# A change to a kernel

A Trainium2 kernel in raw Bass. Each change is traced through the code before it is run; then its result is given, and at the end why.

## The inputs

From the reference program:

~~~python
D_MODEL = 1024
BATCH = 1
SEQ = 128
DEPTH = 4
DEC_BATCH = 1
DEC_SEQ = 512
PAST_LEN = 128
GRID_W = 64
N_MIXERS = 3
N_HEADS = 16
N_KV_HEADS = 4
HEAD_DIM = D_MODEL // N_HEADS
Q_PER_KV = N_HEADS // N_KV_HEADS
QKV_DIM = (N_HEADS + 2 * N_KV_HEADS) * HEAD_DIM
WINDOW = 128
BLOCK = 128
ROPE_THETA = 10000.0
POOL_WINDOWS = (2, 4, 8, 16)
N_POOL_GROUPS = 4
POOL_GROUP_DIM = D_MODEL // N_POOL_GROUPS
N_FFT_GROUPS = 4
FFT_GROUP_DIM = D_MODEL // N_FFT_GROUPS
D_FF = ((8 * D_MODEL // 3 + 127) // 128) * 128
CONV_W = 3
EPS = 1e-6
NEG_INF = -1e30
N_ATTN_LAYERS = (DEPTH + 2) // 3
N_POOL_LAYERS = (DEPTH + 1) // 3
N_FFT_LAYERS = DEPTH // 3
kernel_name = 'hybrid_diffusion_prefix_trunk_step'
_drawn_inputs = setup_inputs
def setup_inputs(seed: int = 0) -> dict:
    key = jax.random.key(seed)
    ks = jax.random.split(key, 24)
    def nrm(k, shape, scale=1.0):
        return jax.random.normal(k, shape, jnp.float32) * scale
    cache_shape = (DEC_BATCH, N_ATTN_LAYERS, PAST_LEN, N_KV_HEADS, HEAD_DIM)
    return {
        'x_prompt': nrm(ks[0], (BATCH, SEQ, D_MODEL)),
        'x_sample': nrm(ks[1], (DEC_BATCH, DEC_SEQ, D_MODEL)),
        'cache_k': nrm(ks[2], cache_shape),
        'cache_v': nrm(ks[3], cache_shape),
        'c': nrm(ks[4], (DEC_BATCH, D_MODEL)),
        'c_ctx': nrm(ks[5], (D_MODEL,)),
        'norm_mix': 1.0 + nrm(ks[6], (DEPTH, D_MODEL), 0.1),
        'norm_ffn': 1.0 + nrm(ks[7], (DEPTH, D_MODEL), 0.1),
        'ada_w': nrm(ks[8], (DEPTH, D_MODEL, 6 * D_MODEL), 0.5 * D_MODEL ** -0.5),
        'ada_b': nrm(ks[9], (DEPTH, 6 * D_MODEL), 0.02),
        'attn_w_qkv': nrm(ks[10], (N_ATTN_LAYERS, D_MODEL, QKV_DIM), D_MODEL ** -0.5),
        'attn_q_norm': 1.0 + nrm(ks[11], (N_ATTN_LAYERS, HEAD_DIM), 0.1),
        'attn_k_norm': 1.0 + nrm(ks[12], (N_ATTN_LAYERS, HEAD_DIM), 0.1),
        'attn_sink': nrm(ks[13], (N_ATTN_LAYERS, N_HEADS)),
        'attn_w_o': nrm(ks[14], (N_ATTN_LAYERS, N_HEADS * HEAD_DIM, D_MODEL), (N_HEADS * HEAD_DIM) ** -0.5),
        'pool_w': nrm(ks[15], (N_POOL_LAYERS, N_POOL_GROUPS, POOL_GROUP_DIM, POOL_GROUP_DIM), POOL_GROUP_DIM ** -0.5),
        'pool_scale': 1.0 + nrm(ks[16], (N_POOL_LAYERS, D_MODEL), 0.1),
        'fnet_w': nrm(ks[17], (N_FFT_LAYERS, D_MODEL, D_MODEL), D_MODEL ** -0.5),
        'ffn_w_in': nrm(ks[18], (DEPTH, D_MODEL, 2 * D_FF), D_MODEL ** -0.5),
        'ffn_conv_w': nrm(ks[19], (DEPTH, CONV_W, 2 * D_FF), CONV_W ** -0.5),
        'ffn_conv_b': nrm(ks[20], (DEPTH, 2 * D_FF), 0.02),
        'ffn_w_out': nrm(ks[21], (DEPTH, D_FF, D_MODEL), D_FF ** -0.5),
    }
def setup_inputs(seed=0):
    import zlib
    import numpy as np
    out = dict(_drawn_inputs(seed))
    spreads = {}
    factors = {'cache_k': 3.174, 'attn_q_norm': 8.0, 'attn_sink': 8.0, 'ffn_conv_b': 5.079}
    for name, (base, spread) in spreads.items():
        noise = np.random.default_rng([zlib.crc32(name.encode()), seed]).standard_normal(out[name].shape)
        drawn = base * np.exp(spread * noise) if base else spread * noise
        out[name] = __import__('jax').numpy.asarray(drawn.astype(out[name].dtype))
    for name, factor in factors.items():
        out[name] = (out[name] * factor).astype(out[name].dtype)
    return out
~~~

## The kernel

This version passes the check below. Parts that the changes do not touch are left out, as marked.

~~~python
from contextlib import ExitStack
import numpy as np
import concourse.bass as bass
from concourse import mybir
F32 = mybir.dt.float32
F32R = mybir.dt.float32r
ALU = mybir.AluOpType
ACT = mybir.ActivationFunctionType
P = 128
D = 1024
KT = D // P
LAT, CTX = 512, 128
LAT0, CTX0 = 1, 514
NT = 644
NH = NT // 2
DEPTH = 4
KINDS = ("attn", "pool", "fnet", "attn")
HD = 64
NHEADS = 16
FF = 2816
FT = FF // P
HALF = FT // 2
AW = 256
NCH = 6 * D // AW
CT = AW // P
EPS = 1e-6
NEG = -1e30
POOL_PAD = 8
POOL_W = 672
# ... lines 30 to 34 left out
SH0 = NT - 2
UNIT0 = [sum(MIX_UNITS[k] + FFN_UNITS for k in KINDS[:i]) for i in range(DEPTH + 1)]
SQ0 = [sum(2 * KT + (10 if k == "attn" else 0) for k in KINDS[:i]) for i in range(DEPTH)]
RMS0 = [sum(2 + (10 if k == "attn" else 0) for k in KINDS[:i]) for i in range(DEPTH)]
# ... lines 39 to 41 left out
        self.eng, self.sem, self.n, self.off = eng, sem, 0, 0
    def link(self, ins):
        self.n += 1
        ins.then_inc(self.sem, 1)
        self.eng.wait_ge(self.sem, self.n + self.off)
# ... lines 47 to 51 left out
def build(nc, t):
    with ExitStack() as ctx:
        def sb(name, shape, dt=F32, stack=None):
            return (stack or ctx).enter_context(nc.sbuf_tensor(name, shape, dt))
        def sem(name):
            return ctx.enter_context(nc.semaphore(name))
# ... lines 58 to 72 left out
        pool_gate = sb("pool_gate", [P, KT, 2])
        conv = sb("conv", [P, DEPTH * 2 * FT, 4])
# ... lines 75 to 91 stand in the diff
            gate_act = sb("gate_act", [P, NT], F32, a)
            prod = sb("prod", [P, NT], F32, a)
            scaled = [sb(f"scaled{s}", [P, NT], F32, a) for s in range(2)]
        tmp_store = sb("tmp_store", [P, 6 * (NT + 12)])
# ... lines 96 to 98 left out
        with ExitStack() as a:
            qkv = sb("qkv", [P, 12, NT], F32, a)
            v_tok = sb("v_tok", [P, 5, 256], F32, a)
            ck = sb("ck", [P, 2, P], F32, a)
            cv = sb("cv", [P, 256], F32, a)
            rope_cos = sb("rope_cos", [P, LAT], F32, a)
# ... lines 105 to 111 stand in the diff
        with ExitStack() as a:
# ... lines 113 to 122 left out
            tab_raw = sb("tab_raw", [P, 10, 512], F32, a)
# ... lines 124 to 130 stand in the diff
        raw_in = [sem(f"raw_in{s}") for s in range(2)]
# ... lines 132 to 135 left out
        setup_done = sem("setup_done")
        sq_made = sem("sq_made")
# ... lines 138 to 143 stand in the diff
        conv_init = sem("conv_init")
        rms_made = sem("rms_made")
        rstd_made = sem("rstd_made")
# ... lines 147 to 159 left out
        qk_ready = sem("qk_ready")
# ... lines 161 to 170 left out
        ol_made = sem("ol_made")
# ... lines 172 to 175 left out
        tabl_made = sem("tabl_made")
# ... lines 177 to 179 left out
        out_sent = sem("out_sent")
# ... lines 181 to 185 left out
        def rms_base(layer, second):
            return RMS0[layer] + (1 + (10 if KINDS[layer] == "attn" else 0) if second else 0)
# ... lines 188 to 191 left out
        def halves(ap):
            return ap.rearrange("p (a b) -> p a b", a=2)
# ... lines 194 to 196 left out
        for layer, kind in enumerate(KINDS):
# ... lines 198 to 205 left out
            for half in range(2):
                units += [(KT, t["w_in"], (2 * layer + half) * 2 * HALF + n) for n in range(2 * HALF)]
# ... lines 208 to 214 stand in the diff
        N_SETUP = 5 + 2 * len(PADS)
        STAGE_IN = (5, 6, 6, 11)
        TOKEN_BLOCKS = [LAT0 + P * n for n in range(LAT // P)] + [CTX0]
        KEYS = ((128, 384), (0, 384), (0, 384), (0, 256), (128, 256))
        BLOCKS = ((1, 2, 3), (0, 1, 2, 3), (0, 1, 2, 3), (0, 1, 3), (1,))
        WORK = [(nb, tile) for nb in range(5) for tile in range(KT)]
        block = ctx.enter_context(nc.Block())
        @block.sync
        def _(sp):
            def load_unit(u, par, k, src):
                if not isinstance(u, int) or u >= 2:
                    sp.wait_ge(lo_made, u - 1)
                sp.dma_start(w_raw[par][:, 0:k, :], src).then_inc(raw_in[par], 16)
# ... lines 228 to 231 left out
            def load_chunk(c, par, src):
                if not isinstance(c, int) or c >= 2:
                    sp.wait_ge(ada_mm, c - 1)
                sp.dma_start(ada_w[par][:], src).then_inc(ada_in[par], 16)
# ... lines 236 to 244 left out
            sp.dma_start(x[:], t["x"]).then_inc(x_in, 16)
            for c in range(2, FIRST_CHUNKS):
                load_chunk(c, c % 2, chunk_rows(c))
            for layer, kind in enumerate(KINDS):
                u0 = UNIT0[layer]
                if layer:
                    load_units(u0, 2)
                    sp.wait_ge(unit_done, u0)
                a = layer // 3
                if kind == "attn":
                    for dst, src in ((rope_cos[:], t["rope_cos"]), (rope_sin[:], t["rope_sin"]),
                                     (band[:], t["band"]), (ck[:], t["cache_k"][a]), (cv[:], t["cache_v"][a])):
                        sp.dma_start(dst, src).then_inc(stage_in, 16)
                elif kind == "pool":
                    sp.dma_start(inv_count[:], t["inv_count"]).then_inc(stage_in, 16)
                else:
                    for n in range(2):
                        sp.dma_start(tab_raw[:, 5 * n:5 * n + 5, :],
                                     t["dft"][5 * n:5 * n + 5].rearrange("k p c -> p k c")).then_inc(tab_in[n], 16)
                    sp.wait_ge(tabl_made, 1)
                    sp.dma_start(tab_raw[:, 0, :], t["dft"][10]).then_inc(tab_in[0], 16)
                for n in range(MIX_UNITS[kind]):
                    if n >= 2:
                        load_units(u0 + n, 1)
                    if layer == 0 and FIRST_CHUNKS + n < NCH:
                        load_chunk(FIRST_CHUNKS + n, n % 2, chunk_rows(FIRST_CHUNKS + n))
# ... lines 271 to 278 stand in the diff
                    c0 = NCH * (layer + 1) + half * NCH // 2
                    with sp.Fori(0, HALF // 2) as i:
# ... lines 281 to 293 left out
            for o in range(KT):
                wait_taken(sp, UNIT0[DEPTH] - KT + o)
                sp.dma_start(t["y"][:, o, :], x[:, o, :]).then_inc(out_sent, 16)
            sp.wait_ge(out_sent, 16 * (4 + KT))
        @block.gpsimd
        def _(pool):
            pool.memset(ones[:], 1.0).then_inc(setup_done, 1)
            pool.memset(eps[:], EPS).then_inc(setup_done, 1)
            pool.sem_inc(conv_done, 2)
            pool.sem_inc(prod_made, 1)
# ... lines 304 to 310 stand in the diff
            for layer in range(DEPTH):
                for second in (False, True):
                    m = 2 * layer + second
                    for kk in range(1, KT):
                        pool.wait_ge(sq_made, sq_base(layer, second) + kk + 1)
                        if kk > 1:
                            pool.wait_ge(sq_added, (KT - 1) * m + kk - 1)
# ... lines 318 to 328 stand in the diff
                    for n, (w, b) in enumerate(((w_hi, b_hi), (w_hi, b_lo), (w_lo, b_hi))):
                        for hf in range(2):
                            mm = pe.matmul(ps[:, 2 * par + hf, 0:NH], w[par][:, kk, :],
                                           b[:, hf * NH:(hf + 1) * NH],
                                           start=(kk == 0 and n == 0), stop=(kk == k - 1 and n == 2))
                mm.then_inc(unit_done, 1)
            def h_tiles(kk):
# ... lines 336 to 338 left out
            def unit_pair(u, layer, second):
# ... lines 340 to 343 left out
                for kk in range(KT):
                    pe.wait_ge(hl_made, KT * (2 * layer + second) + kk + 1)
                    for s in range(2):
                        for n, (w, b) in enumerate(((w_hi, h_hi), (w_hi, h_lo), (w_lo, h_hi))):
                            for hf in range(2):
                                mm = pe.matmul(ps[:, 2 * s + hf, 0:NH], w[s][:, kk, :],
                                               b[:, kk, hf * NH:(hf + 1) * NH],
                                               start=(kk == 0 and n == 0), stop=(kk == KT - 1 and n == 2))
                        if kk == KT - 1:
# ... lines 353 to 374 stand in the diff
                    pe.wait_ge(ada_row, c)
                for r in range(2):
                    for j in range(4):
                        mm = pe.matmul(ps[32 * j:32 * j + 32, ADA_ROWS, 0:AW], cond_act[:, 4 * r + j, :],
                                       ada_w[par][:, 4 * r + j, :], start=(r == 0), stop=(r == 1),
                                       skip_group_check=True)
                mm.then_inc(ada_mm, 1)
            def ada_turn(c):
# ... lines 383 to 388 left out
                mm.then_inc(ada_col, 1)
            pe.wait_ge(const_in, 16 * len(CONSTS))
            pe.wait_ge(setup_done, N_SETUP)
# ... lines 392 to 397 left out
            for layer, kind in enumerate(KINDS):
                u0 = UNIT0[layer]
                def first_layers_chunk(n):
# ... lines 401 to 403 left out
                    if layer == 0 and n and c - 1 < NCH:
# ... lines 405 to 434 stand in the diff
                        nb, tile = WORK[w - w0]
# ... lines 436 to 448 stand in the diff
                            mm.then_inc(s_done, 1)
                    def turn(w):
# ... lines 451 to 456 stand in the diff
                                mm = pe.transpose(ps[:, 4 + hd, b * P:(b + 1) * P],
                                                  prob[w % 2][hd][:, b * P:(b + 1) * P], ident[:])
                            mm.then_inc(t_done, 1)
                    def values(w):
                        nb, tile = WORK[w - w0]
                        ga = tile // 4
                        if w - w0 >= 2:
                            pe.wait_ge(ol_made, w - 1)
# ... lines 465 to 472 left out
                        mm.then_inc(o_done, 1)
# ... lines 474 to 480 left out
                    pe.wait_ge(ol_made, 40 * (a + 1))
# ... lines 482 to 487 left out
                elif kind == "pool":
                    for n in range(KT):
                        g = n // 2
                        def ready(kk):
                            pe.wait_ge(hl_made, KT * 2 * layer + 2 * g + kk + 1)
# ... lines 493 to 499 stand in the diff
                            if tb == 0:
                                pe.wait_ge(hl_made, KT * 2 * layer + 2 * g + 2)
                            if tb == 4:
                                pe.wait_ge(ftl_made, 7 * g + 1)
                            elif g:
                                pe.wait_ge(ftl_made, 7 * (g - 1) + (5 if tb == 0 else tb + 1))
                            at = TOKEN_BLOCKS[tb]
# ... lines 507 to 515 stand in the diff
                                pe.wait_ge(ftl_made, 7 * (g - 1) + 5 + c + 1)
                            for tb in range(5):
                                latent = tb < 4
                                out = ps[:, 2 * c, :] if latent else ps[:, 2 * c + 1, 0:CTX]
                                for part in range(2):
# ... lines 521 to 527 stand in the diff
                                                       stop=(tb in (3, 4) and part == 1 and n == 2))
                            mm.then_inc(ft_mm, 1)
# ... lines 530 to 533 left out
                for half in range(2):
                    ub = u0 + MIX_UNITS[kind] + half * (2 * HALF + KT)
                    c0 = NCH * (layer + 1) + half * NCH // 2
# ... lines 537 to 568 left out
        def _(act):
            def split_hi(u, par, k, turn):
                if not isinstance(u, int) or u >= 2:
                    act.wait_ge(unit_done, u - 1)
                act.wait_ge(raw_in[par], turn * 16 + 16)
                act.activation(w_hi[par][:, 0:k, :], w_raw[par][:, 0:k, :], ACT.Copy).then_inc(hi_made, 1)
# ... lines 575 to 577 left out
            def square_free(layer, second, kk):
                m = 2 * layer + second
# ... lines 580 to 586 stand in the diff
                    act.wait_ge(sq_added, (KT - 1) * m)
                    if second and KINDS[layer] == "attn":
                        act.wait_ge(heads_summed, 10 * (layer // 3 + 1))
            def square(kk, src):
                dst = sq_sum if kk == 0 else sq[kk % 2]
                act.activation(dst[:], src, ACT.Square).then_inc(sq_made, 1)
            def square_tile(layer, second, kk):
                if layer == 0 and not second:
                    act.wait_ge(x_in, 16)
                else:
# ... lines 597 to 608 stand in the diff
                shift = 24 if second else 0
                md = mods[layer % 2]
                if not explicit(layer, second):
                    act.wait_ge(gain_made, m + 1)
                    act.activation(h_hi[:, :, SH0:NT], md[:, shift:shift + KT, :], ACT.Copy)
                    for kk in range(KT):
                        for at, n, cnd in STREAMS:
# ... lines 616 to 624 stand in the diff
                    if pooling and kk >= 2:
                        act.wait_ge(pool_made, kk - 1)
                    for at, n, cnd in STREAMS:
# ... lines 628 to 647 left out
            act.wait_ge(setup_done, N_SETUP)
# ... lines 649 to 653 left out
            for layer, kind in enumerate(KINDS):
                u0 = UNIT0[layer]
                norm(layer, False)
# ... lines 657 to 678 stand in the diff
                        ga, r = tile // 4, tile % 4
                        lo, hi = KEYS[nb]
                        hi = 512 if nb < 4 else hi
                        for hd in range(2):
# ... lines 683 to 685 left out
                            act.activation(prob[w % 2][hd][:, lo:hi], prob[w % 2][hd][:, lo:hi], ACT.Exp,
                                           bias=st[:, 1:2], scale=HD ** -0.5, accum_out=st[:, 2:3])
                            act.activation(st[:, 3:4], sink[:, a, head:head + 1], ACT.Exp,
                                           bias=st[:, 1:2]).then_inc(exp_made, 1)
# ... lines 690 to 698 left out
                    def out_hi(w):
                        nb, tile = WORK[w - w0]
                        act.wait_ge(o_done, w + 1)
                        act.activation(h_hi[:, tile, TOKEN_BLOCKS[nb]:TOKEN_BLOCKS[nb] + P],
                                       ps[:, 6 + w % 2, 0:P], ACT.Copy).then_inc(oh_made, 1)
                    for w in range(w0, w0 + 42):
                        if w < w0 + 40:
                            exps(w)
                        if w - w0 >= 2:
                            out_hi(w - 2)
# ... lines 709 to 714 stand in the diff
                            act.activation(ab_hi[:, tb, :], ps[:, 4 + tb % 4, :], ACT.Copy).then_inc(fth_made, 1)
                        for c in range(2):
                            act.wait_ge(ft_mm, 7 * g + 5 + c + 1)
                            act.activation(h_hi[:, 2 * g + c, LAT0:LAT0 + LAT], ps[:, 2 * c, :], ACT.Copy)
# ... lines 719 to 724 left out
                def up_step(u, par, half_u, pair, v, k_next):
                    isint = isinstance(v, int)
                    split_hi(u + 2, par, k_next, half_u + 1)
                    act.wait_ge(taken[par], half_u + 1)
# ... lines 729 to 778 left out
        def _(dve):
# ... lines 780 to 787 left out
            def ada_copy(c):
# ... lines 789 to 791 left out
                dve.tensor_copy(ada_rows[:], ps[:, ADA_ROWS, 0:AW]).then_inc(ada_row, 1)
            def ada_add(c, layer, tile):
                dve.wait_ge(ada_col, c + 1)
                cols = ps[:, ADA_COLS, 0:2 * CT].rearrange("p (n c) -> p n c", c=2)
                if isinstance(tile, int):
                    sl = slice(tile, tile + CT)
                    dve.tensor_tensor(mods[layer % 2][:, sl, :], cols, ada_bias[:, layer, sl, :],
                                      ALU.add).then_inc(ada_done, 1)
# ... lines 800 to 805 stand in the diff
                base = KT * m
# ... lines 807 to 809 left out
                dve.scalar_tensor_tensor(gain_now[:], md[:, sc:sc + KT, :], 1.0,
                                         gains[:, layer, int(second), :, :], ALU.add, ALU.mult).then_inc(gain_made, 1)
# ... lines 812 to 817 left out
                if not explicit(layer, second):
                    for kk in range(KT):
                        dve.wait_ge(hh_made, base + kk + 1)
                        if kk == 0:
                            dve.tensor_tensor(h_lo[:, :, SH0:NT], md[:, shift:shift + KT, :],
                                              h_hi[:, :, SH0:NT].bitcast(F32), ALU.subtract)
                        for at, n, cnd in STREAMS:
                            op = dve.scalar_tensor_tensor(h_lo[:, kk, at:at + n], x[:, kk, at:at + n],
                                                          gain_now[:, kk, cnd:cnd + 1],
# ... lines 827 to 835 stand in the diff
                def scaled(kk):
# ... lines 837 to 893 left out
            def update(u, par, o, gate):
# ... lines 895 to 904 left out
                op.then_inc(taken[par], 1)
# ... lines 906 to 914 left out
            for layer, kind in enumerate(KINDS):
                u0 = UNIT0[layer]
                if kind == "pool":
                    dve.wait_ge(unit_done, u0)
                    for s in range(2):
# ... lines 920 to 969 stand in the diff
                        ga, r = tile // 4, tile % 4
                        lo, hi = KEYS[nb]
                        hi = 512 if nb < 4 else hi
                        if w - w0 >= 2:
                            dve.wait_ge(t_done, 2 * (w - 1))
                        for hd in range(2):
# ... lines 976 to 982 left out
                            dve.tensor_scalar(st[:, 1:2], st[:, 0:1], -(HD ** -0.5), neg_sink[:, a, head:head + 1],
                                              ALU.mult, ALU.min).then_inc(max_made, 1)
                    def normed(w):
# ... lines 986 to 992 left out
                        for hd in range(2):
                            dve.tensor_scalar(prob[w % 2][hd][:, lo:hi], prob[w % 2][hd][:, lo:hi],
                                              st[:, hd, 5:6], None, ALU.mult).then_inc(p_ready, 1)
# ... lines 996 to 1096 left out
def shape_constants():
# ... lines 1098 to 1109 left out
    inv = np.zeros((4, POOL_W - 2 * POOL_PAD), f)
    for g, w in enumerate(WINDOWS):
        for n, at in ((LAT, POOL_LAT), (CTX, POOL_CTX)):
            tt = np.arange(n)
            count = np.clip(tt + w - w // 2, 0, n) - np.clip(tt - w // 2, 0, n)
# ... lines 1115 to 1125 stand in the diff
    pick = np.zeros((P, 2), f)
    for j in range(4):
        pick[32 * j, 0] = pick[32 * j + 1, 1] = 1.0
# ... lines 1129 to 1135 stand in the diff
        out = np.zeros((P, KT, NT), np.float32)
        for rows, at in ((lat, LAT0), (ctx_rows, CTX0)):
            out[:, :, at:at + len(rows)] = rows.T.reshape(KT, P, len(rows)).transpose(1, 0, 2)
# ... lines 1139 to 1151 left out
    cond[:, :, 0] = i["c"][0].reshape(KT, P).T
# ... lines 1153 to 1159 stand in the diff
    conv = column(conv)[:, :, :, pairs].transpose(0, 1, 3, 2).reshape(P, DEPTH * 2 * FT, 4)
    head_gain = np.stack([np.tile(i["attn_q_norm"], (1, 2)), np.tile(i["attn_k_norm"], (1, 2))], -1)
    ck = i["cache_k"][0].reshape(2, P, 2, P).transpose(0, 3, 2, 1)
# ... lines 1163 to 1198 left out
~~~

## The check

Each version is built for the chip and then run in the instruction-level simulator with its race detector on. The run must end, and the outputs must be finite and agree with the reference within bounds. A version can fail by a data race, a semaphore race, a deadlock, NaN or inf, wrong values, a read of memory that it has not written, or a refusal by the build. The simulator fills memory that was never written with NaN and refuses most reads of bytes that still belong to an earlier tile.

## Change 1, to the kernel above

~~~diff
--- before.py
+++ after.py
@@ -75,17 +75,20 @@
         head_gain = sb("head_gain", [P, 2, 2])
         sink = sb("sink", [P, 2, NHEADS])
         neg_sink = sb("neg_sink", [P, 2, NHEADS])
-        ones = sb("ones", [P, P])
-        ones_head = sb("ones_head", [P, P])
+        ones = sb("ones", [P, 1])
+        two_heads = sb("two_heads", [P, 2])
         ident = sb("ident", [P, P])
         pick = sb("pick", [P, 2])
         eps = sb("eps", [P, 1])
         u_pad = [sb(f"u_pad{s}", [P, NT + 2]) for s in range(2)]
         rstd = sb("rstd", [P, NT])
+        rms = sb("rms", [P, 5, 2])
+        inv_rms = sb("inv_rms", [P, 5, 2])
         with ExitStack() as a:
             sq = [sb(f"sq{s}", [P, NT], F32, a) for s in range(2)]
             sq_sum = sb("sq_sum", [P, NT], F32, a)
-            rms = sb("rms", [P, NT], F32, a)
+            inv_wide = sb("inv_wide", [P, 5, P], F32, a)
+            sb("unused", [P, NT - 5 * P], F32, a)
             xn = [sb(f"xn{s}", [P, NT], F32, a) for s in range(2)]
         with ExitStack() as a:
             conv_out = [sb(f"conv_out{s}", [P, NT], F32, a) for s in range(2)]
@@ -105,7 +108,6 @@
             rope_sin = sb("rope_sin", [P, LAT], F32, a)
             band = sb("band", [P, 512], F32, a)
             swapped = sb("swapped", [P, LAT], F32, a)
-            head_rstd = sb("head_rstd", [P, NT], F32, a)
             prob = [[sb(f"prob{s}{hd}", [P, 512], F32, a) for hd in range(2)] for s in range(2)]
             probT = [[sb(f"probT{s}{hd}", [P, 512], F32, a) for hd in range(2)] for s in range(2)]
             stat = sb("stat", [P, 2, 2, 8], F32, a)
@@ -124,7 +126,9 @@
         stage_store = sb("stage_store", [P, 64 * 256 + 64])
         assert stage_store is not None and tmp_store is not None
         ps = ctx.enter_context(nc.psum_tensor("ps", [P, 8, 512], F32))
-        SSQ, ADA_ROWS, ADA_COLS = 4, 6, 7
+        INV_LAT, INV_CTX, ADA_ROWS, ADA_COLS = 4, 5, 6, 7
+        SUMS = slice(256, 266)
+        Q0, K0, V0 = 4, 2, 0
         const_in = sem("const_in")
         x_in = sem("x_in")
         stage_in = sem("stage_in")
@@ -138,6 +142,10 @@
         sq_added = sem("sq_added")
         sum_done = sem("sum_done")
         heads_summed = sem("heads_summed")
+        inv_made = sem("inv_made")
+        inv_small = sem("inv_small")
+        inv_turned = sem("inv_turned")
+        qk_normed = sem("qk_normed")
         gain_made = sem("gain_made")
         qkv_out = sem("qkv_out")
         u_padded = sem("u_padded")
@@ -208,7 +216,7 @@
                 units += [(HALF, t["w_out"], (2 * layer + half) * KT + n) for n in range(KT)]
         assert len(units) == UNIT0[DEPTH]
         CONSTS = ((cond, "cond"), (ada_bias, "ada_bias"), (gains, "gains"), (pool_scale, "pool_scale"),
-                  (pick, "pick"), (ones_head, "ones_head"), (ident, "ident"), (conv, "conv"),
+                  (pick, "pick"), (two_heads, "two_heads"), (ident, "ident"), (conv, "conv"),
                   (head_gain, "head_gain"), (sink, "sink"))
         JOINED = ((LAT0, CTX0 - LAT0, 0), (CTX0, CTX, 1))
         PADS = ((0, LAT0), (LAT0 + LAT, 1), (CTX0 + CTX, NT - CTX0 - CTX))
@@ -271,8 +279,8 @@
                 if kind == "attn":
                     sp.wait_ge(qk_ready, 10 * (a + 1))
                     sp.wait_ge(qkv_out, 12 * (a + 1))
-                    sp.dma_start(t["new_k"][a], qkv[:, 8:10, CTX0:CTX0 + CTX]).then_inc(out_sent, 16)
-                    sp.dma_start(t["new_v"][a], qkv[:, 10:12, CTX0:CTX0 + CTX]).then_inc(out_sent, 16)
+                    sp.dma_start(t["new_k"][a], qkv[:, K0:K0 + 2, CTX0:CTX0 + CTX]).then_inc(out_sent, 16)
+                    sp.dma_start(t["new_v"][a], qkv[:, V0:V0 + 2, CTX0:CTX0 + CTX]).then_inc(out_sent, 16)
                 for half in range(2):
                     ub = u0 + MIX_UNITS[kind] + half * (2 * HALF + KT)
                     up_row = (2 * layer + half) * 2 * HALF
@@ -304,7 +312,7 @@
             pool.sem_inc(fl_made, 1)
             for s in range(2):
                 pool.memset(u_pad[s][:], 0.0).then_inc(setup_done, 1)
-            pool.memset(rstd[:, SH0:NT], 1.0).then_inc(setup_done, 1)
+            pool.memset(rstd[:], 1.0).then_inc(setup_done, 1)
             for hx in (h_hi, h_lo):
                 for a0, n in PADS:
                     pool.memset(hx[:, :, a0:a0 + n].bitcast(F32), 0.0).then_inc(setup_done, 1)
@@ -318,11 +326,13 @@
                         pool.tensor_tensor(sq_sum[:], sq_sum[:], sq[kk % 2][:], ALU.add).then_inc(sq_added, 1)
         @block.tensor
         def _(pe):
-            def unit(u, par, k, rhs, ready=None, prior=None):
+            def unit(u, par, k, rhs, ready=None, prior=None, middle=None):
                 pe.wait_ge(lo_made, u + 1)
                 if prior is None or not isinstance(prior, int) or prior > 0:
                     pe.wait_ge(taken[par], prior)
                 for kk in range(k):
+                    if middle and kk == k // 2:
+                        middle()
                     if ready:
                         ready(kk)
                     b_hi, b_lo = rhs(kk)
@@ -353,22 +363,36 @@
                             mm.then_inc(unit_done, 1)
                     if kk == KT // 2:
                         sum_squares(layer, second)
+                turn_back(rms_base(layer, second))
+            def block_sums(src, sel, cols):
+                for tb in range(5):
+                    at = TOKEN_BLOCKS[tb]
+                    c0 = SUMS.start + 2 * tb
+                    mm = pe.matmul(ps[:, INV_CTX, c0:c0 + cols], src[:, at:at + P], sel, start=True, stop=True)
+                return mm
+            def turn_back(r):
+                pe.wait_ge(inv_made, r + 1)
+                for tb in range(5):
+                    out = ps[:, INV_LAT, tb * P:(tb + 1) * P] if tb < 4 else ps[:, INV_CTX, 0:P]
+                    mm = pe.transpose(out, inv_wide[:, tb, :], ident[:])
+                mm.then_inc(inv_turned, 1)
             def sum_squares(layer, second):
                 m = 2 * layer + second
                 pe.wait_ge(sq_added, (KT - 1) * (m + 1))
                 if m:
-                    pe.wait_ge(rms_made, rms_base(layer, second))
-                for hf in range(2):
-                    mm = pe.matmul(ps[:, SSQ + hf, 0:NH], ones[:], sq_sum[:, hf * NH:(hf + 1) * NH],
-                                   start=True, stop=True)
-                mm.then_inc(sum_done, 1)
-            def sum_heads(layer, n):
-                pe.wait_ge(sq_made, SQ0[layer] + KT + n + 1)
-                pe.wait_ge(rms_made, RMS0[layer] + 1 + n)
-                for hf in range(2):
-                    mm = pe.matmul(ps[:, SSQ + hf, 0:NH], ones_head[:], sq[n % 2][:, hf * NH:(hf + 1) * NH],
-                                   start=True, stop=True)
-                mm.then_inc(heads_summed, 1)
+                    pe.wait_ge(rstd_made, m)
+                if second and KINDS[layer] == "attn":
+                    pe.wait_ge(ol_made, 40 * (layer // 3 + 1))
+                block_sums(sq_sum, ones[:], 1).then_inc(sum_done, 1)
+            def sum_heads(layer, i):
+                a = layer // 3
+                pe.wait_ge(sq_made, SQ0[layer] + KT + i + 1)
+                pe.wait_ge(rstd_made, 2 * layer + 1)
+                if i:
+                    pe.wait_ge(qk_normed, 10 * a + i)
+                block_sums(sq[i % 2], two_heads[:], 2).then_inc(heads_summed, 1)
+            def turn_heads(layer, i):
+                turn_back(RMS0[layer] + 1 + i)
             def ada_multiply(c, par, turn):
                 pe.wait_ge(ada_in[par], turn * 16 + 16)
                 if not isinstance(c, int) or c >= 1:
@@ -405,30 +429,33 @@
                         ada_turn(c - 1)
                 if explicit(layer, False):
                     sum_squares(layer, False)
+                    turn_back(rms_base(layer, False))
                 if kind == "attn":
                     a = layer // 3
                     unit_pair(u0, layer, False)
                     first_layers_chunk(0)
                     for n in range(1, 12):
                         if n >= 2:
-                            unit(u0 + n, n % 2, KT, h_tiles, None, (u0 + n) // 2)
+                            unit(u0 + n, n % 2, KT, h_tiles, None, (u0 + n) // 2,
+                                 (lambda: sum_heads(layer, n - 3)) if n >= 3 else None)
                         first_layers_chunk(n)
-                        if n <= 10:
-                            sum_heads(layer, n - 1)
-                    pe.wait_ge(qkv_out, 12 * (a + 1))
+                        if n >= 3:
+                            turn_heads(layer, n - 3)
                     if layer == 0:
                         ada_turn(FIRST_CHUNKS + 11)
                         pe.wait_ge(ada_done, FIRST_CHUNKS + 12)
+                    sum_heads(layer, 9)
                     for v in range(2):
                         if v or a:
                             pe.wait_ge(v_ready, 2 * a + v)
                         for tb in range(5):
                             at = TOKEN_BLOCKS[tb]
                             mm = pe.transpose(ps[:, 6 + tb // 4, (tb % 4) * P:(tb % 4 + 1) * P],
-                                              qkv[:, 10 + v, at:at + P], ident[:])
+                                              qkv[:, V0 + v, at:at + P], ident[:])
                         mm.then_inc(v_turned, 1)
+                        if v == 0:
+                            turn_heads(layer, 9)
                     pe.wait_ge(v_ready, 2 * (a + 1))
-                    pe.wait_ge(qk_ready, 10 * (a + 1))
                     pe.wait_ge(stage_in, 16 * STAGE_IN[layer])
                     w0 = 40 * a
                     def scores(w):
@@ -436,13 +463,14 @@
                         ga = tile // 4
                         if w - w0 >= 2:
                             pe.wait_ge(max_made, 2 * (w - 1))
+                        pe.wait_ge(qk_ready, 10 * a + tile + 3)
                         for hd in range(2):
                             rows = slice(HD * hd, HD * hd + HD)
-                            q = qkv[rows, tile, TOKEN_BLOCKS[nb]:TOKEN_BLOCKS[nb] + P]
+                            q = qkv[rows, Q0 + tile, TOKEN_BLOCKS[nb]:TOKEN_BLOCKS[nb] + P]
                             out = ps[:, 2 * (w % 2) + hd, :]
                             lo, hi = KEYS[nb]
                             first = TOKEN_BLOCKS[nb] + lo - P
-                            mm = pe.matmul(out[:, lo:hi], q, qkv[rows, 8 + ga, first:first + hi - lo],
+                            mm = pe.matmul(out[:, lo:hi], q, qkv[rows, K0 + ga, first:first + hi - lo],
                                            start=True, stop=True)
                             if nb < 4:
                                 mm = pe.matmul(out[:, 384:512], q, ck[rows, ga, :], start=True, stop=True)
@@ -451,6 +479,8 @@
                         nb, _ = WORK[w - w0]
                         for hd in range(2):
                             pe.wait_ge(p_ready, 2 * w + hd + 1)
+                            if w == w0:
+                                pe.wait_ge(qk_normed, 10 * (a + 1))
                             if w - w0 >= 1:
                                 pe.wait_ge(pt_made, 2 * (w - 1) + hd + 1)
                             for b in BLOCKS[nb]:
@@ -493,7 +523,7 @@
                         unit(u0 + n, n % 2, 2, lambda kk: (h_hi[:, 2 * g + kk, :], h_lo[:, 2 * g + kk, :]),
                              ready, (u0 + n) // 2)
                 else:
-                    pe.wait_ge(tabl_made, 11)
+                    pe.wait_ge(tabl_made, 2)
                     for g in range(4):
                         for tb in range(5):
                             e = 7 * g + tb
@@ -507,9 +537,10 @@
                             for kk in range(2):
                                 for n, (hx, tab) in enumerate(((h_hi, tab_hi), (h_hi, tab_lo), (h_lo, tab_hi))):
                                     mm = pe.matmul(ps[:, 4 + tb % 4, :], hx[:, 2 * g + kk, at:at + P],
-                                                   tab[:, 8 + kk, :], start=(kk == 0 and n == 0),
+                                                   tab[:, kk, :], start=(kk == 0 and n == 0),
                                                    stop=(kk == 1 and n == 2))
                             mm.then_inc(ft_mm, 1)
+                        pe.wait_ge(tabl_made, 11)
                         pe.wait_ge(ftl_made, 7 * g + 5)
                         for c in range(2):
                             if g:
@@ -521,7 +552,7 @@
                                     col = part * 256 + c * P
                                     for n, (ab, tab) in enumerate(((ab_hi, tab_hi), (ab_hi, tab_lo),
                                                                    (ab_lo, tab_hi))):
-                                        rhs = (tab[:, 4 * part + tb, :] if latent
+                                        rhs = (tab[:, 2 + 4 * part + tb, :] if latent
                                                else tab[:, 10, part * P:part * P + P])
                                         mm = pe.matmul(out, ab[:, tb, col:col + P], rhs,
                                                        start=(tb in (0, 4) and part == 0 and n == 0),
@@ -580,7 +611,6 @@
                 if kk == 0:
                     if m:
                         act.wait_ge(sum_done, m)
-                        act.wait_ge(rstd_made, rms_base(layer, second))
                 elif kk >= 3:
                     act.wait_ge(sq_added, (KT - 1) * m + kk - 2)
                 elif m:
@@ -597,12 +627,13 @@
                     wait_taken(act, last_update(layer, second, kk))
                 square_free(layer, second, kk)
                 square(kk, x[:, kk, :])
-            def root(i, done, used, scale):
+            def root(i, done, used, scale, cols):
                 act.wait_ge(done, used)
                 if i:
-                    act.wait_ge(rstd_made, i)
-                act.activation(halves(rms[:]), ps[:, SSQ:SSQ + 2, 0:NH], ACT.Sqrt, bias=eps[:, 0:1],
-                               scale=scale).then_inc(rms_made, 1)
+                    act.wait_ge(inv_made, i)
+                act.activation(rms[:, :, 0:cols],
+                               ps[:, INV_CTX, SUMS].rearrange("p (b c) -> p b c", c=2)[:, :, 0:cols], ACT.Sqrt,
+                               bias=eps[:, 0:1], scale=scale).then_inc(rms_made, 1)
             def norm(layer, second):
                 m = 2 * layer + second
                 r = rms_base(layer, second)
@@ -616,9 +647,9 @@
                             op = act.activation(h_hi[:, kk, at:at + n], x[:, kk, at:at + n], ACT.Identity,
                                                 scale=gain_now[:, kk, cnd:cnd + 1])
                         op.then_inc(hh_made, 1)
-                    root(r, sum_done, m + 1, 1.0 / D)
+                    root(r, sum_done, m + 1, 1.0 / D, 1)
                     return
-                root(r, sum_done, m + 1, 1.0 / D)
+                root(r, sum_done, m + 1, 1.0 / D, 1)
                 for kk in range(KT):
                     act.wait_ge(xn_made, KT * (layer - 1) + kk + 1)
                     pooling = KINDS[layer] == "pool" and not second
@@ -657,22 +688,24 @@
                 if kind == "attn":
                     a = layer // 3
                     for n in range(12):
+                        i = n - K0
+                        if i >= 1:
+                            root(RMS0[layer] + i, heads_summed, 10 * a + i, 1.0 / HD, 2)
                         split_next(u0 + n)
                         wait_taken(act, u0 + n)
-                        if 2 <= n < 10:
-                            act.wait_ge(heads_summed, 10 * a + n - 1)
-                        elif n < 2 and layer:
+                        if i >= 2:
+                            act.wait_ge(heads_summed, 10 * a + i - 1)
+                        elif i >= 0 and layer:
                             act.wait_ge(sq_added, (KT - 1) * (2 * layer + 1))
                         for at, nn, cnd in JOINED:
                             src, bias = scaled[n % 2][:, at:at + nn], scaled[n % 2][:, SH0 + cnd:SH0 + cnd + 1]
-                            if n < 10:
-                                op = act.activation(sq[n % 2][:, at:at + nn], src, ACT.Square, bias=bias)
+                            if i >= 0:
+                                op = act.activation(sq[i % 2][:, at:at + nn], src, ACT.Square, bias=bias)
                                 if cnd:
                                     op.then_inc(sq_made, 1)
                             op = act.activation(qkv[:, n, at:at + nn], src, ACT.Identity, bias=bias)
                         op.then_inc(qkv_out, 1)
-                        if 1 <= n <= 10:
-                            root(RMS0[layer] + n, heads_summed, 10 * a + n, 1.0 / HD)
+                    root(RMS0[layer] + 10, heads_summed, 10 * (a + 1), 1.0 / HD, 2)
                     w0 = 40 * a
                     def exps(w):
                         nb, tile = WORK[w - w0]
@@ -709,6 +742,7 @@
                         if 1 <= w - w0 <= 40:
                             turned(w - 1)
                 if kind == "fnet":
+                    act.wait_ge(tabl_made, 11)
                     for g in range(4):
                         for tb in range(5):
                             act.wait_ge(ft_mm, 7 * g + tb + 1)
@@ -800,6 +834,15 @@
                 else:
                     dve.tensor_tensor(mods[layer % 2][:, bass.ds(tile, CT), :], cols,
                                       ada_bias[:, layer, bass.ds(tile, CT), :], ALU.add).then_inc(ada_done, 1)
+            def invert(r, cols):
+                dve.wait_ge(rms_made, r + 1)
+                if r:
+                    dve.wait_ge(inv_turned, r)
+                dve.reciprocal(inv_rms[:, :, 0:cols], rms[:, :, 0:cols]).then_inc(inv_small, 1)
+                dve.wait_ge(inv_small, r + 1)
+                dve.tensor_copy(inv_wide[:].rearrange("p b (c n) -> p b c n", c=cols),
+                                inv_rms[:, :, 0:cols].unsqueeze(3).broadcast_to((P, 5, cols, P // cols))
+                                ).then_inc(inv_made, 1)
             def norm(layer, second):
                 m = 2 * layer + second
                 r = rms_base(layer, second)
@@ -827,9 +870,11 @@
                                                           h_hi[:, kk, at:at + n].bitcast(F32),
                                                           ALU.mult, ALU.subtract)
                         op.then_inc(hl_made, 1)
-                dve.wait_ge(rms_made, r + 1)
-                dve.reciprocal(rstd[:, 0:SH0], rms[:, 0:SH0]).then_inc(rstd_made, 1)
-                dve.wait_ge(rstd_made, r + 1)
+                invert(r, 1)
+                dve.wait_ge(inv_turned, r + 1)
+                dve.tensor_copy(rstd[:, LAT0:LAT0 + LAT], ps[:, INV_LAT, :])
+                dve.tensor_copy(rstd[:, CTX0:CTX0 + CTX], ps[:, INV_CTX, 0:CTX]).then_inc(rstd_made, 1)
+                dve.wait_ge(rstd_made, m + 1)
                 if not explicit(layer, second):
                     return
                 pooling = KINDS[layer] == "pool" and not second
@@ -920,50 +965,59 @@
                         dve.memset(hp[s][:, 0:POOL_LAT], 0.0)
                         dve.memset(hp[s][:, POOL_LAT + LAT:POOL_CTX], 0.0)
                         own.link(dve.memset(hp[s][:, POOL_CTX + CTX:POOL_W], 0.0))
-                if kind == "fnet":
-                    for n in range(11):
+                def split_tables(rows):
+                    for n in rows:
                         dve.wait_ge(tabh_made, n + 1)
                         dve.tensor_tensor(tab_lo[:, n, :], tab_raw[:, n % 10, :], tab_hi[:, n, :].bitcast(F32),
                                           ALU.subtract).then_inc(tabl_made, 1)
+                if kind == "fnet":
+                    split_tables(range(2))
                 norm(layer, False)
+                if kind == "fnet":
+                    split_tables(range(2, 11))
                 gate = pool_gate if kind == "pool" else mods[layer % 2][:, 16:16 + KT, :]
                 if kind == "attn":
                     a = layer // 3
                     r0 = RMS0[layer] + 1
                     dve.wait_ge(stage_in, 16 * STAGE_IN[layer])
-                    def rotate(n):
-                        dve.wait_ge(rms_made, r0 + n + 1)
-                        dve.reciprocal(head_rstd[:], rms[:]).then_inc(rstd_made, 1)
-                        dve.wait_ge(rstd_made, r0 + n + 1)
+                    def rotate(i):
+                        n = K0 + i
+                        dve.wait_ge(inv_turned, r0 + i + 1)
                         dve.wait_ge(qkv_out, 12 * a + n + 1)
-                        both = slice(LAT0, CTX0 + CTX)
-                        own.link(dve.scalar_tensor_tensor(qkv[:, n, both], qkv[:, n, both],
-                                                          head_gain[:, a, n // 8:n // 8 + 1], head_rstd[:, both],
-                                                          ALU.mult, ALU.mult))
                         lat = qkv[:, n, LAT0:LAT0 + LAT]
+                        which = 0 if n >= Q0 else 1
+                        for tokens, inv in ((lat, ps[:, INV_LAT, :]),
+                                            (qkv[:, n, CTX0:CTX0 + CTX], ps[:, INV_CTX, 0:CTX])):
+                            op = dve.scalar_tensor_tensor(tokens, tokens, head_gain[:, a, which:which + 1], inv,
+                                                          ALU.mult, ALU.mult)
+                        op.then_inc(qk_normed, 1)
+                        dve.wait_ge(qk_normed, 10 * a + i + 1)
                         own.link(dve.stream_shuffle(swapped[:], lat, [(p + 16) % 32 for p in range(32)]))
                         own.link(dve.tensor_tensor(swapped[:], swapped[:], rope_sin[:], ALU.mult))
                         own.link(dve.tensor_tensor(lat, lat, rope_cos[:], ALU.mult))
                         dve.tensor_tensor(lat, lat, swapped[:], ALU.add).then_inc(qk_ready, 1)
-                        dve.wait_ge(qk_ready, 10 * a + n + 1)
                     for n in range(12):
                         if n >= 2:
                             dve.wait_ge(qkv_out, 12 * a + n - 1)
+                        if n >= 3:
+                            invert(r0 + n - 3, 2)
                         rescale(u0 + n, n % 2)
                         split_next(u0 + n)
                         if layer == 0:
                             ada_copy(FIRST_CHUNKS + n)
                             if n:
                                 ada_add(FIRST_CHUNKS + n - 1, 0, CT * (FIRST_CHUNKS + n - 1))
-                        if 1 <= n <= 10:
-                            rotate(n - 1)
+                        if n >= 3:
+                            rotate(n - 3)
                     if layer == 0:
                         ada_add(FIRST_CHUNKS + 11, 0, CT * (FIRST_CHUNKS + 11))
+                    invert(r0 + 9, 2)
                     for v in range(2):
                         dve.wait_ge(v_turned, 2 * a + v + 1)
                         dve.tensor_copy(v_tok[:, 0:4, v * P:(v + 1) * P],
                                         ps[:, 6, :].rearrange("p (b c) -> p b c", b=4))
                         dve.tensor_copy(v_tok[:, 4, v * P:(v + 1) * P], ps[:, 7, 0:P]).then_inc(v_ready, 1)
+                    rotate(9)
                     w0 = 40 * a
                     def masked(w):
                         nb, tile = WORK[w - w0]
@@ -1115,11 +1169,11 @@
             inv[g, at - POOL_PAD:at - POOL_PAD + n] = 1.0 / count
     dft = np.zeros((11, P, 512), f)
     ang = 2 * np.pi * ((tok[:, None] * tok[None]) % LAT) / LAT
-    dft[0:4] = (np.cos(ang) / np.sqrt(LAT * 256.0)).reshape(4, P, LAT)
-    dft[4:8] = (-np.sin(ang) / np.sqrt(LAT * 256.0)).reshape(4, P, LAT)
+    dft[2:6] = (np.cos(ang) / np.sqrt(LAT * 256.0)).reshape(4, P, LAT)
+    dft[6:10] = (-np.sin(ang) / np.sqrt(LAT * 256.0)).reshape(4, P, LAT)
     ch = np.arange(256)
     ang = 2 * np.pi * ((ch[:, None] * ch[None]) % 256) / 256
-    dft[8:10] = np.concatenate([np.cos(ang), np.sin(ang)], 1).reshape(2, P, 512)
+    dft[0:2] = np.concatenate([np.cos(ang), np.sin(ang)], 1).reshape(2, P, 512)
     ang = 2 * np.pi * ((p[:, None] * p[None]) % CTX) / CTX
     dft[10, :, 0:128] = np.cos(ang) / np.sqrt(CTX * 256.0)
     dft[10, :, 128:256] = -np.sin(ang) / np.sqrt(CTX * 256.0)
@@ -1129,7 +1183,7 @@
     return {
         "rope_cos": np.cos(angle).astype(f), "rope_sin": (sign * np.sin(angle)).astype(f), "band": band,
         "inv_count": np.broadcast_to(inv, (P,) + inv.shape), "dft": dft, "pick": pick,
-        "ones_head": (p[:, None] // HD == p[None] // HD).astype(f), "ident": np.eye(P, dtype=f),
+        "two_heads": (p[:, None] // HD == np.arange(2)[None]).astype(f), "ident": np.eye(P, dtype=f),
     }
 def lay_out(i):
     def token_columns(lat, ctx_rows):
@@ -1153,7 +1207,7 @@
     cond[:, :, 1] = i["c_ctx"].reshape(KT, P).T
     heads = [8 * (tl // 4) + 4 * hd + tl % 4 for tl in range(KT) for hd in range(2)]
     qcols = np.concatenate([np.arange(HD * h, HD * h + HD) for h in heads])
-    cols = np.concatenate([qcols, np.arange(D, D + 512)])
+    cols = np.concatenate([np.arange(D + 256, D + 512), np.arange(D, D + 256), qcols])
     pairs = [n for j in range(FT) for n in (j, FT + j)]
     w_in = unit_rows(i["ffn_w_in"], KT).reshape(DEPTH, 2 * FT, P, KT * P)[:, pairs].reshape(-1, P, KT * P)
     conv = np.concatenate([i["ffn_conv_w"], i["ffn_conv_b"][:, None]], 1)
~~~

### Trace

1. Hunks in order.
- SBUF: `ones` shrinks to [P,1]; `two_heads` [P,2] replaces `ones_head`; small `rms`/`inv_rms` [P,5,2] are permanent; `inv_wide` [P,5,P] plus 4 unused floats takes the old `rms` place.
- `head_rstd` leaves the stage arena, so `prob` and later buffers move down.
- PSUM: INV_LAT=4, INV_CTX=5, sums in bank 5, columns 256:266. Tile order becomes V 0-1, K 2-3, Q 4-11.
- New semaphores: inv_made, inv_small, inv_turned, qk_normed. Constants and `new_k`/`new_v` slices follow.
- gpsimd memsets all of `rstd`.
- PE: `middle`, `block_sums`, `turn_back`, new `sum_heads`, reordered waits in attention and fnet.
- ACT: a wait leaves `square_free`; `root` and the head loop change; fnet waits tabl_made 11.
- DVE: `invert`, new rstd copies, `rotate`, split tables in two parts. Host: dft rows, two_heads, qkv columns.

2. Space and aliasing. 5·128+4 = 644 = NT, so the arena keeps its length. By allocation order `inv_wide` falls where `prod` does. Could DVE overwrite a live `prod`? `invert` waits rms_made, which follows sum_done, which follows squares of x after its last update; those updates follow the down matmuls that consume the split product. In the other direction, DVE waits inv_turned before any rescale feeds a new product. Whether `prod` has columns read but unwritten stands in left-out lines; the four unused floats are not judged.

3. Shapes of the sums. `block_sums` uses stationary src[:, at:at+128] and a moving operand of 1 or 2 columns, giving [128 tokens, cols] at 256+2·tb; tb=4 ends at 266. Token starts 1,129,257,385,514 end at 642, inside 644. Each matmul is its own start/stop group. The Trainium skill's PSUM page says `first_mm` clears bits, not data, in the bank, so five consecutive starts in bank 5 leave earlier sums intact; no accumulation group is open there (unit groups use banks 0-3).

4. Values. `root` reads stride 2 with cols=1, so the unwritten second column is never touched. `invert` copies inv[token,b,c] to 128/cols columns; rearranged destination [P,5,cols,128/cols] equals the broadcast source shape. After transposition row p holds head p//64, as `two_heads` defines. All F32. `rotate` has a single PSUM tensor input, `inv`, with tokens and the gain in SBUF, which VectorE allows. `which` is 0 from Q0=4 on. Columns D+256:D+512 are V, D:D+256 K, then q, matching V0, K0, Q0.

5. Root chain numbering: norm r=RMS0, heads RMS0+1..+10, second RMS0+11. Can ACT overwrite `rms` early? It waits inv_made i, after the reciprocal and the copy. Can DVE overwrite `inv_wide` early? `if r: dve.wait_ge(inv_turned, r)`. The copy's read of the reciprocal is closed by inv_small.

6. Banks 4 and 5 in attention, head i. PE sums wait rstd_made 2·layer+1 and, for i>0, qk_normed 10a+i, so DVE has finished reading head i-1. ACT reads the sums before inv_made; the turn waits inv_made; DVE reads after inv_turned. The same-bank accesses are therefore ordered. In `rotate` only the second op increments qk_normed; VectorE is strict FIFO, so the bank 4 read precedes it.

7. Head-loop deadlock, first trip n=3, a=0. PE unit 3 at kk=4 calls sum_heads(0), waiting the square ACT makes at n=2. ACT at n=3 runs root 1 on heads_summed 1; DVE at n=3 inverts, then rescales after unit 3 ends; PE turns head 0; rotate(0) waits inv_turned and qkv_out 3, made at ACT n=2. No cycle. Middle n=7: sum_heads(4) needs qk_normed 4, from rotate(3) at DVE n=6, fed by PE's turn at n=6. The lambda is called inside that same trip, so `n` is right. Last n=11: sum_heads(8), turn 8, rotate 8.

8. Tail. PE sum_heads(9) needs qk_normed 9 (rotate 8) and the square of tile 11. ACT makes the final root, DVE invert(r0+9) precedes its v copies. PE transposes v=0, turns head 9, then waits v_ready 1 for v=1. DVE copies v=0, v=1, then rotate(9). Every wait has an earlier independent producer. In layer 0 `ada_add` 11 precedes the invert, and PE's ada_turn precedes its wait.

9. Removed qkv_out wait. V tiles 0 and 1 must be written before transposition: ACT writes them before its square at n=11, which sum_heads(9) awaits. Removed qk_ready 10: scores use banks 0-3, last read by rescale 11; PE waits v_ready 2(a+1), issued by DVE after it. Q tile t is head i=t+2, and `10 * a + tile + 3` counts it; K heads 0 and 1 come earlier.

10. Could probability transposes into banks 4 and 5 meet rotate(9)'s reads? `if w == w0: pe.wait_ge(qk_normed, 10 * (a + 1))` orders them. The second norm's sums wait ol_made 40(a+1), whose values consumed the earlier transposes.

11. Removed end wait in `rotate`: the next shuffle overwrites `swapped` while the previous add might read it. The next rotate waits qk_normed, incremented by a DVE op issued after that add on a FIFO engine, so the add is finished.

12. Removed rstd_made wait in `square_free`: `sq_sum` is now read only by the sums, covered by `sum_done, m`. `sq[i%2]` for i≥2 waits heads_summed i-1, which is head i-2.

13. Non-explicit norm: PE unit_pair sums at kk=4, then turns at the end; ACT root after its hi loop, DVE invert after its lo loop. The pair needs only hl_made, so PE reaches the turn. rstd is copied from banks 4 and 5; rstd_made counts m+1, matching `sum_squares`. Padding in `rstd` stays 1.0, finite.

14. fnet. Rows 0-1 are now channel tables, so tabl_made 2 suffices for the first stage; 2+4·part+tb covers 2..9; PE waits 11 before the second stage. SP reloads raw row 0 after tabl_made 1. DVE finishes the norm, then splits 2..10; ACT waits 11 before writing `ab_hi`, closing any reuse of raw table space. The lines making tab_hi are left out; the old order had all splits before DVE's norm, so the hi copies cannot hang on that norm. First-stage writes to bank 4 wait hl_made, issued after the rstd copies.

15. Weighing: no fault was found. The riskiest new access is the reuse of bank 5 for sums and turned inverses while DVE reads it; `pe.wait_ge(qk_normed, 10 * a + i)` closes it. Residual doubt lies in unseen lines that may use padding columns or rstd_made. The forecast is that the version passes.

Verdict before the run: it passes the check (chance of passing: 83 in 100).

### Result

The version passed the check.

## Why change 1 passed

A near version read memory that it had not written, or went out of bounds:

~~~text
RuntimeError: Attempt to read data for sbuf tensor rstd (id: 38) accessed memory that's partially uninitialized
~~~

From that version to this one:

~~~diff
--- before.py
+++ after.py
@@ -313,5 +313,5 @@
             for s in range(2):
                 pool.memset(u_pad[s][:], 0.0).then_inc(setup_done, 1)
-            pool.memset(rstd[:, SH0:NT], 1.0).then_inc(setup_done, 1)
+            pool.memset(rstd[:], 1.0).then_inc(setup_done, 1)
             for hx in (h_hi, h_lo):
                 for a0, n in PADS:
@@ -689,7 +689,9 @@
                     a = layer // 3
                     for n in range(12):
+                        i = n - K0
+                        if i >= 1:
+                            root(RMS0[layer] + i, heads_summed, 10 * a + i, 1.0 / HD, 2)
                         split_next(u0 + n)
                         wait_taken(act, u0 + n)
-                        i = n - K0
                         if i >= 2:
                             act.wait_ge(heads_summed, 10 * a + i - 1)
@@ -704,6 +706,4 @@
                             op = act.activation(qkv[:, n, at:at + nn], src, ACT.Identity, bias=bias)
                         op.then_inc(qkv_out, 1)
-                        if i >= 1:
-                            root(RMS0[layer] + i, heads_summed, 10 * a + i, 1.0 / HD, 2)
                     root(RMS0[layer] + 10, heads_summed, 10 * (a + 1), 1.0 / HD, 2)
                     w0 = 40 * a
@@ -743,4 +743,5 @@
                             turned(w - 1)
                 if kind == "fnet":
+                    act.wait_ge(tabl_made, 11)
                     for g in range(4):
                         for tb in range(5):
~~~

The weak point is `rstd`. The old `dve.reciprocal(rstd[:, 0:SH0], rms[:, 0:SH0])` wrote columns 0 to 641 in one run. The new code writes only `rstd[:, LAT0:LAT0 + LAT]`, columns 1 to 512, and `rstd[:, CTX0:CTX0 + CTX]`, columns 514 to 641. With a memset of `rstd[:, SH0:NT]` alone, columns 642 and 643 are set, and columns 0 and 513 are written by no printed line.

The near version did just that. Its message names `rstd` as "partially uninitialized", which fits those two columns. The message does not name the reader; it is likely a full-width use in lines left out.

`pool.memset(rstd[:], 1.0).then_inc(setup_done, 1)` gives the two pads a finite value that no later printed write changes. It is ordered before the copies: ACT waits `setup_done` at `N_SETUP` before its layer loop, its `root` raises `rms_made`, and DVE's copies follow through `inv_turned`. The count still holds: 5 memsets plus 2 × 3 pads.

The rule, that a version can fail by a read of memory that it has not written, comes from the check's text and the message. The pads' effect on a chip was not run.

The trace in hindsight. The forecast was right. Step 13 decided it with "Padding in `rstd` stays 1.0, finite", though without quoting the memset or naming columns 0 and 513; step 15 ranked bank 5 above it.

Step 12, "read only by the sums": Pool also reads it in `pool.tensor_tensor(sq_sum[:], sq_sum[:], ...)`; the sums' `sq_added` wait covers that.

Step 13, "needs only hl_made": the pair also calls `sum_squares`, which waits `sq_added` and, for m above 0, `rstd_made`.

Steps 2, 13 and 14 rest partly on left-out lines. In step 14, `hl_made` follows the `rstd` copies only if `explicit` holds for the fnet layer, and that definition is not printed.

The pass settles step 15's doubt about padding columns in the simulator.

To carry over. When one full-width write of a buffer is replaced by writes to its used ranges, list the gap columns and find the line that initialises each before any full-width read.
